# A change to a kernel

A Trainium2 kernel in raw Bass for eight cores. Each change is traced through the code before it is run; then its result is given, and at the end why.

## The inputs

From the reference program:

~~~python
D_MODEL = 2048
BATCH = 1
SEQ = 16384
DEPTH = 2
DEC_BATCH = 8
DEC_SEQ = 32
PAST_LEN = 1024
N_MIXERS = 2
N_CONV_LAYERS = (DEPTH + 1) // 2
N_POOL_LAYERS = DEPTH // 2
CONV_WIDTH = 3
CONV_HIST = CONV_WIDTH - 1
POOL_WINDOWS = (2, 4, 8, 16)
POOL_GROUPS = len(POOL_WINDOWS)
POOL_GC = D_MODEL // POOL_GROUPS
POOL_HIST = max(POOL_WINDOWS) - 1
D_FF = 4 * D_MODEL
EPS = 1e-6
def setup_inputs(seed: int = 0) -> dict:
    key = jax.random.key(seed)
    ks = jax.random.split(key, 16)
    f32 = jnp.float32
    D = D_MODEL
    return {
        "x_prompt": jax.random.normal(ks[0], (BATCH, SEQ, D), f32),
        "x_sample": jax.random.normal(ks[1], (DEC_BATCH, DEC_SEQ, D), f32),
        "cache_conv": jax.random.normal(ks[2], (N_CONV_LAYERS, DEC_BATCH, CONV_HIST, D), f32),
        "cache_pool": jax.random.normal(ks[3], (N_POOL_LAYERS, DEC_BATCH, POOL_HIST, D), f32),
        "mix_norm": 1.0 + 0.02 * jax.random.normal(ks[4], (DEPTH, D), f32),
        "ffn_norm": 1.0 + 0.02 * jax.random.normal(ks[5], (DEPTH, D), f32),
        "conv_w_in": jax.random.normal(ks[6], (N_CONV_LAYERS, D, 3 * D), f32) * D ** -0.5,
        "conv_w": jax.random.normal(ks[7], (N_CONV_LAYERS, CONV_WIDTH, D), f32) * CONV_WIDTH ** -0.5,
        "conv_w_out": jax.random.normal(ks[8], (N_CONV_LAYERS, D, D), f32) * D ** -0.5,
        "pool_w": jax.random.normal(ks[9], (N_POOL_LAYERS, POOL_GROUPS, POOL_GC, POOL_GC), f32) * POOL_GC ** -0.5,
        "pool_scale": 1.0 + 0.02 * jax.random.normal(ks[10], (N_POOL_LAYERS, D), f32),
        "ffn_w1": jax.random.normal(ks[11], (DEPTH, D, D_FF), f32) * D ** -0.5,
        "ffn_w2": jax.random.normal(ks[12], (DEPTH, D_FF, D), f32) * D_FF ** -0.5,
        "final_norm": 1.0 + 0.02 * jax.random.normal(ks[13], (D,), f32),
    }
~~~

## The kernel

This version passes the check below.

~~~python
import numpy as np
from contextlib import ExitStack
import concourse.bass as bass
import concourse.mybir as mybir
from concourse.bass_utils import run_bass_kernel_spmd
F32 = mybir.dt.float32
BF16 = mybir.dt.bfloat16
AF = mybir.ActivationFunctionType
ALU = mybir.AluOpType
D, DFF, NPC, NS = 2048, 8192, 2048, 32
NCORES = 8
KC, HG, NG, PGC = D // 128, 8, DFF // 1024, D // 512
CONV_HIST, POOL_HIST = 2, 15
HALO = CONV_HIST + POOL_HIST
EPS = 1e-6
WINDOWS = (2, 4, 8, 16)
P, T, W = 3, 700, 350
NB, NMAIN, NSQ, NRT, NQ, NXS = 8, 6, 8, 3, 3, 6
ZLAG = 3
LATE = 3
NSLAB = 160
G_MIX0, G_MIX1, G_FFN0, G_FFN1, G_FIN, PSCALE, TAP = 0, 1, 2, 3, 4, 5, 6
NVEC = 9
GAIN = (G_MIX0, G_FFN0, G_MIX1, G_FFN1, G_FIN)
LASTP = HALO + NPC - 2 * T
SEGS = [[(0, T)], [(0, T)], [(0, LASTP), (LASTP, T - LASTP)]]
SAMP0 = LASTP
UW = T + 4
QH = 16 + POOL_HIST
QW = 2 * QH + W
SW = QW
NSTATE = 2 * HALO
def pieces(p, s):
    c0, c1 = s * W, (s + 1) * W
    return [(max(c0, a), min(c1, a + n) - max(c0, a), k)
            for k, (a, n) in enumerate(SEGS[p]) if a < c1 and c0 < a + n]
def make_items():
    out, due, late = [], [], []
    count = 0
    def put(item):
        out.append(item)
    def tile(item):
        nonlocal count
        put(item)
        count += 1
        while due and due[0][0] <= count:
            put(due.pop(0)[1])
    def later(lag, *new):
        for item in new:
            due.append((count + lag, item))
        due.sort(key=lambda d: d[0])
    def flush(i, s):
        for d in [d for d in due if d[1][0] in ("ss", "rc") and d[1][2:4] == (i, s)]:
            due.remove(d)
            put(d[1])
    def summed(p, i, s, m, lag):
        later(lag, ("ss", p, i, s, m))
        if m == KC - 1:
            later(lag + 2, ("rc", p, i, s))
    def first_norm(s):
        for m in range(KC):
            put(("z0", 0, m, s))
            put(("ss", 0, 0, s, m))
        put(("rc", 0, 0, s))
    first_norm(0)
    for p in range(P):
        n = 0
        for mp in range(KC // 2):
            for kind in (1, 2, 0):
                for s in range(2):
                    if (p, mp, kind, s) == (0, 0, 1, 1):
                        first_norm(1)
                    for j in range(2):
                        tile(("in", p, mp, kind, s, j))
                        n += 1
                        if p > 0 and n == 4:
                            flush(4, 1)
                        if p > 0 and 4 < n <= 4 + KC:
                            put(("fin", p - 1, n - 5, 1))
        for blk in range(2):
            for s in range(2):
                for m in range(8 * blk, 8 * blk + 8):
                    tile(("wo", p, m, s))
                    summed(p, 1, s, m, 3)
        for l in range(2):
            i = 2 * l + 1
            if l == 0:
                flush(1, 0)
            for n in range(2 * HG):
                tile(("h", p, l, n // HG, n % HG, 0))
                if l == 1 and n < LATE:
                    late.append(("ev",) + (("h", p, l, n // HG, n % HG, 0),))
                    if n == LATE - 1:
                        flush(3, 0)
                        out.extend(late)
                        late.clear()
                if l == 1 and n == LATE:
                    flush(2, 1)
                for k in range(KC):
                    if l == 1 and n == LATE + (14 - LATE) * k // KC:
                        if k == 0:
                            put(("qh", p, 0, 1))
                            put(("qh", p, 1, 1))
                        tile(("pw", p, k, 1))
                        if k + 2 < KC:
                            put(("qh", p, k + 2, 1))
                        if k >= ZLAG:
                            summed(p, 3, 1, k - ZLAG, 5)
                if l == 1 and n == 14:
                    put(("pwend", p, 1))
                    for m in range(KC - ZLAG, KC):
                        summed(p, 3, 1, m, 5)
            if l == 0:
                flush(1, 1)
            for n in range(2 * HG):
                tile(("h", p, l, n // HG, n % HG, 1))
                if l == 1 and n < LATE:
                    late.append(("ev", ("h", p, l, n // HG, n % HG, 1)))
                    if n == LATE - 1:
                        flush(3, 1)
                        out.extend(late)
                        late.clear()
            for g in range(2, NG):
                for m in range(KC):
                    for s in range(2):
                        tile(("f", p, l, g - 2, m, s))
                for q in range(4):
                    for s in range(2):
                        for j in range(2):
                            tile(("h", p, l, g, 2 * q + j, s))
            norm = 2 if l == 0 else 4
            for s in range(2):
                if (l, s) == (1, 0):
                    for n in range(2 * KC):
                        g, m = NG - 2 + n // KC, n % KC
                        tile(("f", p, l, g, m, s))
                        if g == NG - 1:
                            summed(p, 4, s, m, 6)
                        elif p < P - 1:
                            for b in range(2):
                                put(("z0", p + 1, n, b))
                                summed(p + 1, 0, b, n, 3)
                    continue
                for m in range(KC):
                    tile(("ff", p, l, NG - 1, m, s))
                    summed(p, norm, s, m, 4 if (l, s) == (0, 1) else 2)
                    if s == 1 and m == 1 + l:
                        flush(norm, 0)
                    if s == 1 and l == 0:
                        for k in range(KC):
                            if m == 2 + 13 * k // KC:
                                if k == 0:
                                    put(("qh", p, 0, 0))
                                    put(("qh", p, 1, 0))
                                tile(("pw", p, k, 0))
                                if k + 2 < KC:
                                    put(("qh", p, k + 2, 0))
                                if p == P - 1:
                                    tile(("ph", p, k, 0))
                                if k >= ZLAG:
                                    summed(p, 3, 0, k - ZLAG, 5)
                        if m == KC - 1:
                            put(("pwend", p, 0))
                            for k in range(KC - ZLAG, KC):
                                summed(p, 3, 0, k, 5)
                    if s == 1 and l == 1 and m >= 3:
                        for k in range(KC):
                            if m == 3 + 12 * k // KC:
                                put(("fin", p, k, 0))
    flush(4, 1)
    for m in range(KC):
        put(("fin", P - 1, m, 1))
    return out
def slab_of(item):
    k = item[0]
    if k == "in":
        _, p, mp, kind, s, j = item
        return p * NSLAB + 3 * mp + (1, 2, 0).index(kind), j
    if k == "wo":
        _, p, m, s = item
        return p * NSLAB + 24 + m // 2, m % 2
    if k in ("h", "f", "ff"):
        _, p, l, g, a, s = item
        k = k[0]
        at = (8 * g - 4 if g > 1 else 4 * g) if k == "h" else (8 * g + 8 if g < NG - 2 else 4 * g + 32)
        n = p * NSLAB + 32 + 64 * l + at
        return (n + a // 2, a % 2) if k == "h" else (n + a // 4, a % 4)
    return None
def on_pool(item):
    return item[0] == "fin" and item[1] == P - 1 and item[3] == 1 and item[2] % 4 == 3
ITEMS = make_items()
PUT_OFF = {it[1] for it in ITEMS if it[0] == "ev"}
SLAB_LAST = {slab_of(it)[0]: it for it in ITEMS if slab_of(it)}
SLAB_LAST.update({slab_of(it)[0] - 4: it for it in ITEMS if it[0] == "ff"})
class Engine:
    def __init__(self, e):
        self.e, self.seen = e, {}
    def wait_ge(self, sem, value):
        if self.e is not None and self.seen.get(sem.name, 0) < value:
            self.seen[sem.name] = value
            self.e.wait_ge(sem, value)
class Skip:
    def __getattr__(self, name):
        return lambda *a, **k: self
def build_program():
    nc = bass.Bass("TRN2", target_bir_lowering=False)
    def dram(name, shape, kind="ExternalInput"):
        return nc.dram_tensor(name, shape, F32, kind=kind).ap()
    xin = dram("xin", [P, 128, 2, KC, W])
    cvec = dram("cvec", [128, NVEC * KC])
    posv_d = dram("posv", [128, POOL_HIST])
    hist_d = dram("hist", [128, KC * POOL_HIST])
    hist_c = dram("histc", [128, KC * CONV_HIST])
    w_all = dram("w_all", [NSLAB, 128, 4096])
    w_pool = dram("w_pool", [4, 128, 2048])
    y_out = dram("y_out", [P, 128, 2, KC, W], kind="ExternalOutput")
    state_out = dram("state_out", [128, KC, NSTATE], kind="ExternalOutput")
    with ExitStack() as es:
        def sb(name, shape, dt):
            return es.enter_context(nc.sbuf_tensor(name, shape, dt))
        def semaphore(name):
            return es.enter_context(nc.semaphore(name))
        x = sb("x", [128, 2, KC, W], F32)
        z = sb("z", [128, KC, T], BF16)
        scr = sb("scr", [128, 2 * HG, T], BF16)
        slabs = [sb(f"slab{i}", [128, 4096], BF16) for i in range(NB)]
        pslab = [sb(f"pslab{i}", [128, PGC, 512], BF16) for i in range(4)]
        mix = sb("mix", [128, 6 * UW], F32)
        cs, ub, cv = ([mix[:, (2 * a + j) * UW:(2 * a + j + 1) * UW] for j in range(2)] for a in range(3))
        xs = [mix[:, i * UW:i * UW + T] for i in range(NXS)]
        qb = [mix[:, i * QW:(i + 1) * QW] for i in range(NQ)]
        sm = [mix[:, NQ * QW + i * SW:NQ * QW + (i + 1) * SW] for i in range(2)]
        r0, r0sq, r = sb("r0", [128, T], F32), sb("r0sq", [128, T], F32), sb("r", [128, T], F32)
        sq = [sb(f"sq{i}", [128, W], BF16) for i in range(NSQ)]
        rt = [sb(f"rt{i}", [128, W], F32) for i in range(NRT)]
        cvs = sb("cvs", [128, NVEC * KC], F32)
        ones = sb("ones", [128, 128], BF16)
        posv = sb("posv_sb", [128, POOL_HIST], F32)
        tab = sb("tab", [128, 4, POOL_HIST], F32)
        hist = sb("hist_sb", [128, KC, CONV_HIST], F32)
        zhb = sb("zhb", [128, KC, POOL_HIST], BF16)
        ut = sb("ut", [128, KC, CONV_HIST], F32)
        qt = sb("qt", [128, KC, POOL_HIST], F32)
        qh = sb("qh", [128, KC, POOL_HIST], F32)
        st = sb("st", [128, KC, NSTATE], F32)
        ps = es.enter_context(nc.psum_tensor("ps", [128, 8, 512], F32))
        mm_done = semaphore("mm_done")
        act_done = semaphore("act_done")
        dve_done = semaphore("dve_done")
        pool_done = semaphore("pool_done")
        const_in = semaphore("const_in")
        more_in = semaphore("more_in")
        hist_in = semaphore("hist_in")
        slab_full = [semaphore(f"slab_full{i}") for i in range(NB)]
        pslab_full = semaphore("pslab_full")
        x_in = [semaphore(f"x_in{i}") for i in range(8)]
        xs_in = [semaphore(f"xs_in{i}") for i in range(NXS)]
        y_sent = [semaphore(f"y_sent{s}") for s in range(2)]
        state_sent = semaphore("state_sent")
        at = {}
        bank = {}
        slot = {}
        def gv(i, m):
            return cvs[:, i * KC + m:i * KC + m + 1]
        def cols(s):
            return slice(s * W, (s + 1) * W)
        def source(p, m, s):
            return x[:, s, m, :] if p == 0 else xs[m % NXS][:, cols(s)]
        def source_in(p, m, s):
            if p == 0:
                return x_in[4 * s + m // 4], 16
            i = m % NXS
            return xs_in[i], 16 * ((p - 1) * -(-(KC - i) // NXS) + m // NXS + 1)
        def q_before(p, m, s):
            n = s * KC + m - NQ
            return (p, n % KC, n // KC) if n >= 0 else None
        def q_pieces(p, s):
            got, o = [], 0
            for c, n, k in pieces(p, s):
                got.append((c, n, k, o + QH))
                o += QH + n
            return got
        def tensor(eng, e):
            done = n = 0
            users = {}
            def tick(inst, *names):
                nonlocal done
                inst.then_inc(mm_done, 1)
                done += 1
                for name in names:
                    at[name] = (mm_done, done)
            def tile(item):
                nonlocal n
                b = n % NMAIN
                if b in users:
                    eng.wait_ge(*at.get(("out",) + users[b], (dve_done, 0)))
                users[b], bank[item] = item, b
                n += 1
                return b
            def dense(item, view, j, rhs, nk, s):
                b = tile(item)
                for k in range(nk):
                    inst = e.matmul(ps[:, b, :W], view[:, k, j * 128:(j + 1) * 128], rhs[:, k, cols(s)],
                                    start=k == 0, stop=k == nk - 1)
                tick(inst, ("mm",) + item)
            eng.wait_ge(*at.get(("ones",), (dve_done, 0)))
            for it in ITEMS:
                kind, p = it[0], it[1]
                if kind in ("in", "wo", "h", "f", "ff"):
                    sl, j = slab_of(it)
                    s = it[4] if kind == "in" else it[-1]
                    eng.wait_ge(slab_full[sl % NB], 16 * (sl // NB + 1))
                if kind == "in":
                    eng.wait_ge(*at.get(("z0", p, KC - 1, s), (dve_done, 0)))
                    dense(it, slabs[sl % NB][:, :].rearrange("p (k n) -> p k n", k=KC), j, z, KC, s)
                elif kind == "wo":
                    eng.wait_ge(*at.get(("y", p, KC - 1, s), (dve_done, 0)))
                    dense(it, slabs[sl % NB][:, :].rearrange("p (k n) -> p k n", k=KC), j, scr, KC, s)
                elif kind == "h":
                    eng.wait_ge(*at.get(("z", p, 2 * it[2] + 1, KC - 1, s), (act_done, 0)))
                    dense(it, slabs[sl % NB][:, :].rearrange("p (k n) -> p k n", k=KC), j, z, KC, s)
                elif kind == "f":
                    l, g = it[2], it[3]
                    eng.wait_ge(*at.get(("h", p, l, g, HG - 1, s), (act_done, 0)))
                    dense(it, slabs[sl % NB][:, :].rearrange("p (k n) -> p k n", k=HG), j,
                          scr[:, (g % 2) * HG:(g % 2 + 1) * HG, :], HG, s)
                elif kind == "ff":
                    _, p, l, _, m, s = it
                    b = tile(it)
                    for g in (NG - 2, NG - 1):
                        w = sl - 4 * (NG - 1 - g)
                        eng.wait_ge(slab_full[w % NB], 16 * (w // NB + 1))
                        eng.wait_ge(*at.get(("h", p, l, g, HG - 1, s), (act_done, 0)))
                        for k in range(HG):
                            inst = e.matmul(ps[:, b, :W], slabs[w % NB][:, k * 512 + j * 128:k * 512 + (j + 1) * 128],
                                            scr[:, (g % 2) * HG + k, cols(s)],
                                            start=(g, k) == (NG - 2, 0), stop=(g, k) == (NG - 1, HG - 1))
                    tick(inst, ("mm",) + it)
                elif kind == "pw":
                    _, p, m, s = it
                    g = m // PGC
                    eng.wait_ge(pslab_full, 64)
                    eng.wait_ge(*at.get(("z", p, 2, 4 * g + 3, s), (act_done, 0)))
                    dense(it, pslab[g], m % PGC, z[:, g * PGC:(g + 1) * PGC, :], PGC, s)
                elif kind == "ph":
                    _, p, m, s = it
                    g = m // PGC
                    eng.wait_ge(hist_in, 16)
                    b = tile(it)
                    for k in range(PGC):
                        inst = e.matmul(ps[:, b, :POOL_HIST], pslab[g][:, k, (m % PGC) * 128:(m % PGC + 1) * 128],
                                        zhb[:, g * PGC + k, :], start=k == 0, stop=k == PGC - 1)
                    tick(inst, ("mm",) + it)
                elif kind == "ss":
                    _, p, i, s, m = it
                    if m == 0:
                        if ("ss", s) in users:
                            eng.wait_ge(*at.get(("rs",) + users["ss", s], (act_done, 0)))
                        users["ss", s] = (p, i, s)
                    eng.wait_ge(*at.get(("sq", p, i, m, s), (act_done, 0)))
                    tick(e.matmul(ps[:, 6 + s, :W], ones[:, :], sq[slot.get((p, i, m, s), 0)][:, :],
                                  start=m == 0, stop=m == KC - 1), ("ss", p, i, s, m))
        def scalar(eng, e):
            done = nsq = nq = 0
            squared = {}
            held = {}
            def tick(inst, *names):
                nonlocal done
                inst.then_inc(act_done, 1)
                done += 1
                for name in names:
                    at[name] = (act_done, done)
            def square(p, i, m, s, src):
                nonlocal nsq
                b = nsq % NSQ
                if b in squared:
                    eng.wait_ge(*at.get(("ss",) + squared[b], (mm_done, 0)))
                squared[b], slot[p, i, m, s] = (p, i, s, m), b
                nsq += 1
                tick(e.activation(out=sq[b][:, :], in_=src, func=AF.Square), ("sq", p, i, m, s))
            def next_norm(p, i, m, s):
                eng.wait_ge(*at.get(("x", p, i, m, s), (dve_done, 0)))
                if i < 4:
                    read = {1: ("in", p, KC // 2 - 1, 0, s, 1), 2: ("h", p, 0, NG - 1, HG - 1, s),
                            3: ("ph" if p == P - 1 and s == 0 else "pw", p, m // PGC * PGC + 3, s)}[i]
                    eng.wait_ge(*at.get(("mm",) + read, (mm_done, 0)))
                    tick(e.activation(out=z[:, m, cols(s)], in_=x[:, s, m, :], func=AF.Copy, scale=gv(GAIN[i], m)),
                         ("z", p, i, m, s))
                square(p, i, m, s, x[:, s, m, :])
                if on_pool(("fin", p, m, s)) and i == 4:
                    eng.wait_ge(*at.get(("sq", p, i, m, s), (act_done, 0)))
                    tick(e.activation(out=x[:, s, m, :], in_=x[:, s, m, :], func=AF.Copy, scale=gv(G_FIN, m)), ("xg", m))
            eng.wait_ge(const_in, 16)
            for it in ITEMS:
                if it in PUT_OFF:
                    continue
                if it[0] == "ev":
                    it = it[1]
                kind, p = it[0], it[1]
                if kind == "z0":
                    _, p, m, s = it
                    eng.wait_ge(*source_in(p, m, s))
                    square(p, 0, m, s, source(p, m, s))
                elif kind == "in" and it[3] == 2 and it[4] == 1:
                    _, p, mp, _, _, j = it
                    m, u = 2 * mp + j, ub[j]
                    eng.wait_ge(*at.get(("z0", p, KC - 1, 1), (dve_done, 0)))
                    eng.wait_ge(*at.get(("taps", p, mp - 1, j), (dve_done, 0)))
                    eng.wait_ge(*at.get(("consts",), (dve_done, 0)))
                    for k, (a, n) in enumerate(SEGS[p]):
                        tick(e.activation(out=u[:, a + 2 * k:a + 2 * k + 2], func=AF.Copy,
                                          in_=ut[:, m, :] if k == 0 else hist[:, m, :]), ("u hist", p, m))
                    eng.wait_ge(*at.get(("u", p, mp, j, 1), (dve_done, 0)))
                    eng.wait_ge(*at.get(("y", p, m - 2, 1), (dve_done, 0)))
                    for k, (a, n) in enumerate(SEGS[p]):
                        o = a + 2 * (k + 1)
                        tick(e.activation(out=cv[j][:, a:a + n], in_=u[:, o:o + n], func=AF.Copy, scale=gv(TAP + 2, m)),
                             ("tap", p, mp, j))
                    end = SEGS[p][0][1]
                    eng.wait_ge(*at.get(("u hist", p, m), (act_done, 0)))
                    tick(e.activation(out=ut[:, m, :], in_=u[:, end:end + 2], func=AF.Copy), ("u read", p, mp, j))
                    if p == P - 1:
                        e.activation(out=st[:, m, 0:2], in_=u[:, end:end + 2], func=AF.Copy)
                        tick(e.activation(out=st[:, m, 2:4], in_=u[:, SAMP0 + NS + 2:SAMP0 + NS + 4], func=AF.Copy),
                             ("u read", p, mp, j))
                elif kind == "wo":
                    next_norm(p, 1, it[2], it[3])
                elif kind == "h":
                    _, p, l, g, hc, s = it
                    if g >= 2:
                        eng.wait_ge(*at.get(("mm", "f", p, l, g - 2, KC - 1, s), (mm_done, 0)))
                    elif l == 1:
                        eng.wait_ge(*at.get(("mm", "ff", p, 0, NG - 1, KC - 1, s), (mm_done, 0)))
                    else:
                        eng.wait_ge(*at.get(("mm", "wo", p, KC - 1, s), (mm_done, 0)))
                    eng.wait_ge(*at.get(("rt",) + it, (dve_done, 0)))
                    tick(e.activation(out=scr[:, (g % 2) * HG + hc, cols(s)], in_=rt[slot.get(it, 0)][:, :],
                                      func=AF.Square), it)
                elif kind == "ff" or kind == "f" and it[3] == NG - 1:
                    next_norm(p, 2 + 2 * it[2], it[4], it[5])
                elif kind == "pw":
                    _, p, m, s = it
                    eng.wait_ge(*at.get(("q",) + it, (dve_done, 0)))
                    eng.wait_ge(*at.get(("q hist",) + it, (act_done, 0)))
                    q = qb[slot.get(it, 0)]
                    c, n, k, o = q_pieces(p, s)[0]
                    tick(e.activation(out=qt[:, m, :], in_=q[:, o + n - POOL_HIST:o + n], func=AF.Copy),
                         ("q tail",) + it)
                    if m >= ZLAG:
                        next_norm(p, 3, m - ZLAG, s)
                elif kind == "qh":
                    _, p, m, s = it
                    it = ("pw", p, m, s)
                    q = qb[slot.get(it, 0)]
                    eng.wait_ge(*at.get(("y", p, KC - 1, 1), (dve_done, 0)))
                    before = q_before(p, m, s)
                    if before:
                        eng.wait_ge(*at.get(("sums",) + before, (dve_done, 0)))
                        eng.wait_ge(*at.get(("less",) + before, (pool_done, 0)))
                        eng.wait_ge(*at.get(("q tail", "pw") + before, (act_done, 0)))
                    for c, n, k, o in q_pieces(p, s):
                        if k == 1:
                            eng.wait_ge(*at.get(("out", "ph", p, m, 0), (act_done, 0)))
                        if k == 0 and (p, s) > (0, 0):
                            eng.wait_ge(*at.get(("q tail", "pw") + ((p, m, 0) if s else (p - 1, m, 1)), (act_done, 0)))
                        tick(e.activation(out=q[:, o - POOL_HIST:o], in_=qt[:, m, :] if k == 0 else qh[:, m, :],
                                          func=AF.Copy), ("q hist",) + it)
                elif kind == "pwend":
                    for m in range(KC - ZLAG, KC):
                        next_norm(p, 3, m, it[2])
                elif kind == "ph":
                    _, p, m, s = it
                    eng.wait_ge(*at.get(("mm",) + it, (mm_done, 0)))
                    tick(e.activation(out=qh[:, m, :], in_=ps[:, bank[it], :POOL_HIST], func=AF.Copy,
                                      scale=gv(PSCALE, m)), ("out",) + it)
                elif kind == "ss" and it[4] == KC - 1:
                    _, p, i, s, m = it
                    eng.wait_ge(*at.get(it, (mm_done, 0)))
                    if i == 0:
                        eng.wait_ge(*at.get(("cvr", p - 1, KC // 2 - 1, 1), (pool_done, 0)))
                        eng.wait_ge(*at.get(("r", p - 1, 0, s), (dve_done, 0)))
                    else:
                        eng.wait_ge(*at.get(("r", p, i - 1, s) if i > 1 else ("fin", p - 1, KC - 1, s), (dve_done, 0)))
                    to = r0 if i == 0 else r
                    tick(e.activation(out=to[:, cols(s)], in_=ps[:, 6 + s, :W], func=AF.Sqrt, scale=1.0 / D, bias=EPS),
                         ("rs", p, i, s))
        def vector(eng, e):
            done = nrt = nq = 0
            squared, pooled = {}, {}
            def tick(inst, *names):
                nonlocal done
                inst.then_inc(dve_done, 1)
                done += 1
                for name in names:
                    at[name] = (dve_done, done)
            def add_to_x(it, i, m, s):
                eng.wait_ge(*at.get(("mm",) + it, (mm_done, 0)))
                eng.wait_ge(dve_done, summed.get((m, s), 0))
                tick(e.tensor_tensor(out=x[:, s, m, :], in0=ps[:, bank[it], :W], in1=x[:, s, m, :], op=ALU.add),
                     ("x", it[1], i, m, s), ("out",) + it)
                summed[m, s] = done
            def taps(p, mp, j):
                m = 2 * mp + j
                eng.wait_ge(*at.get(("tap", p, mp, j), (act_done, 0)))
                for t in (1, 0):
                    for k, (a, n) in enumerate(SEGS[p]):
                        o = a + 2 * k + t
                        tick(e.scalar_tensor_tensor(out=cv[j][:, a:a + n], in0=ub[j][:, o:o + n], scalar=gv(TAP + t, m),
                                                    in1=cv[j][:, a:a + n], op0=ALU.mult, op1=ALU.add),
                             ("taps", p, mp, j))
                    eng.wait_ge(dve_done, done)
            def pool_end(p, m, s):
                b = pooled[m]
                eng.wait_ge(*at.get(("less", p, m, s), (pool_done, 0)))
                eng.wait_ge(dve_done, sums_done[m])
                for c, n, k, o in q_pieces(p, s):
                    tick(e.scalar_tensor_tensor(out=x[:, s, m, c - s * W:c - s * W + n], in0=sm[b][:, o:o + n], scalar=1.0 / WINDOWS[m // PGC],
                                                in1=x[:, s, m, c - s * W:c - s * W + n], op0=ALU.mult, op1=ALU.add), ("x", p, 3, m, s))
                summed[m, s] = done
            summed, sums_done = {}, {}
            tick(e.memset(ones[:, :], 1.0), ("ones",))
            tick(e.memset(ut[:, :, :], 0.0))
            tick(e.memset(qt[:, :, :], 0.0))
            eng.wait_ge(const_in, 16)
            for it in ITEMS:
                if it in PUT_OFF:
                    continue
                if it[0] == "ev":
                    it = it[1]
                kind, p = it[0], it[1]
                if kind == "z0":
                    _, p, m, s = it
                    eng.wait_ge(*source_in(p, m, s))
                    eng.wait_ge(*at.get(("mm", "h", p - 1, 1, NG - 1, HG - 1, s), (mm_done, 0)))
                    tick(e.tensor_scalar(out=z[:, m, cols(s)], in0=source(p, m, s), scalar1=gv(G_MIX0, m),
                                         scalar2=None, op0=ALU.mult), it)
                elif kind == "rc":
                    _, p, i, s = it
                    to = r0 if i == 0 else r
                    eng.wait_ge(*at.get(("rs", p, i, s), (act_done, 0)))
                    if i == 0:
                        eng.wait_ge(*at.get(("cvr", p - 1, KC // 2 - 1, 1), (pool_done, 0)))
                    tick(e.reciprocal(out=to[:, cols(s)], in_=to[:, cols(s)]), ("r", p, i, s))
                    eng.wait_ge(dve_done, done)
                    if i == 0:
                        tick(e.tensor_tensor(out=r0sq[:, cols(s)], in0=r0[:, cols(s)], in1=r0[:, cols(s)], op=ALU.mult))
                        eng.wait_ge(dve_done, done)
                elif kind == "in":
                    _, p, mp, kd, s, j = it
                    b, m = bank.get(it, 0), 2 * mp + j
                    if it == ("in", 0, 0, 2, 0, 0):
                        eng.wait_ge(more_in, 32)
                        for g, w in enumerate(WINDOWS):
                            tick(e.tensor_scalar(out=tab[:, g, :], in0=posv[:, :], scalar1=float(w), scalar2=1.0 / w,
                                                 op0=ALU.min, op1=ALU.mult))
                        eng.wait_ge(dve_done, done)
                        tick(e.reciprocal(out=tab[:, :, :], in_=tab[:, :, :]), ("consts",))
                    if kd == 0 and s == 0 and j == 0:
                        taps(p, mp, 1)
                    eng.wait_ge(*at.get(("mm",) + it, (mm_done, 0)))
                    if kd == 1:
                        if p > 0:
                            eng.wait_ge(*at.get(("sq", p, 0, KC - 1, 1), (act_done, 0)))
                        tick(e.tensor_tensor(out=cs[j][:, cols(s)], in0=ps[:, b, :W], in1=r0sq[:, cols(s)], op=ALU.mult),
                             ("out",) + it, ("c", p, mp, s, j))
                    elif kd == 2:
                        eng.wait_ge(*at.get(("c", p, mp, s, j), (dve_done, 0)))
                        eng.wait_ge(*at.get(("u read", p, mp - 1, j), (act_done, 0)))
                        for c, n, k in pieces(p, s):
                            o = c + 2 * (k + 1)
                            tick(e.tensor_tensor(out=ub[j][:, o:o + n], in0=cs[j][:, c:c + n],
                                                 in1=ps[:, b, c - s * W:c - s * W + n], op=ALU.mult),
                                 ("out",) + it, ("u", p, mp, j, s))
                        if s == 1 and j == 1:
                            taps(p, mp, 0)
                    else:
                        eng.wait_ge(*at.get(("cvr", p, mp, j), (pool_done, 0)))
                        eng.wait_ge(*at.get(("mm", "ff", p - 1, 1, NG - 1, KC - 1, 1), (mm_done, 0)))
                        tick(e.tensor_tensor(out=scr[:, m, cols(s)], in0=ps[:, b, :W], in1=cv[j][:, cols(s)], op=ALU.mult),
                             ("out",) + it, ("y", p, m, s))
                elif kind == "wo":
                    _, p, m, s = it
                    eng.wait_ge(x_in[4 * s + m // 4], 16 * (p + 1))
                    add_to_x(it, 1, m, s)
                elif kind == "h":
                    _, p, l, g, hc, s = it
                    b = nrt % NRT
                    eng.wait_ge(*at.get(("mm",) + it, (mm_done, 0)))
                    if b in squared:
                        eng.wait_ge(*at.get(squared[b], (act_done, 0)))
                    squared[b], slot[it] = it, b
                    nrt += 1
                    eng.wait_ge(*at.get(("r", p, 2 * l + 1, s), (dve_done, 0)))
                    tick(e.scalar_tensor_tensor(out=rt[b][:, :], in0=ps[:, bank.get(it, 0), :W], scalar=0.0, in1=r[:, cols(s)],
                                                op0=ALU.max, op1=ALU.mult), ("rt",) + it, ("out",) + it)
                elif kind in ("f", "ff"):
                    _, p, l, g, m, s = it
                    add_to_x(it, (2 + 2 * l) if g == NG - 1 else ("part", l, g), m, s)
                elif kind == "pw":
                    _, p, m, s = it
                    b, g = nq % NQ, m // PGC
                    w, q, sums = WINDOWS[g], qb[b], sm[nq % 2]
                    slot[it], pooled[m] = b, nq % 2
                    parts = q_pieces(p, s)
                    before = q_before(p, m, s)
                    if before:
                        eng.wait_ge(*at.get(("less",) + before, (pool_done, 0)))
                        eng.wait_ge(*at.get(("q tail", "pw") + before, (act_done, 0)))
                    nq += 1
                    if m < NQ:
                        eng.wait_ge(*at.get(("y", p, KC - 1, 1), (dve_done, 0)))
                        for c, n, k, o in parts:
                            tick(e.memset(q[:, o - QH:o - POOL_HIST], 0.0))
                    eng.wait_ge(*at.get(("r", p, 2, s), (dve_done, 0)))
                    if p == P - 1 and s == 1:
                        for to, c in ((2 * CONV_HIST, SAMP0), (2 * CONV_HIST + POOL_HIST, SAMP0 + NS)):
                            tick(e.scalar_tensor_tensor(out=st[:, m, to:to + POOL_HIST], in0=x[:, s, m, c - s * W - POOL_HIST:c - s * W],
                                                        scalar=gv(G_MIX1, m), in1=r[:, c - POOL_HIST:c],
                                                        op0=ALU.mult, op1=ALU.mult), ("pool state", m))
                    eng.wait_ge(*at.get(("mm",) + it, (mm_done, 0)))
                    for c, n, k, o in parts:
                        tick(e.scalar_tensor_tensor(out=q[:, o:o + n], in0=ps[:, bank.get(it, 0), c - s * W:c - s * W + n],
                                                    scalar=gv(PSCALE, m), in1=r[:, c:c + n], op0=ALU.mult, op1=ALU.mult),
                             ("out",) + it, ("q",) + it)
                    eng.wait_ge(*at.get(("q hist",) + it, (act_done, 0)))
                    eng.wait_ge(dve_done, done)
                    end = parts[-1][3] + parts[-1][1]
                    if g == 0:
                        tick(e.tensor_tensor(out=sums[:, QH:end], in0=q[:, QH:end], in1=q[:, QH - 1:end - 1], op=ALU.add))
                    else:
                        for c, n, k, o in parts:
                            a = o - POOL_HIST
                            tick(e.tensor_tensor_scan(out=sums[:, a:o + n], data0=q[:, a:o + n], data1=q[:, a - w:o + n - w],
                                                      initial=0.0, op0=ALU.add, op1=ALU.subtract))
                    if p == 0 and s == 0:
                        a = QH + HALO
                        eng.wait_ge(dve_done, done)
                        tick(e.tensor_tensor(out=sums[:, a:a + POOL_HIST], in0=sums[:, a:a + POOL_HIST], in1=tab[:, g, :],
                                             op=ALU.mult))
                    sums_done[m] = done
                    at["sums", p, m, s] = dve_done, done
                    if m > 0:
                        pool_end(p, m - 1, s)
                elif kind == "pwend":
                    pool_end(p, KC - 1, it[2])
                elif kind == "fin" and not on_pool(it):
                    _, p, m, s = it
                    eng.wait_ge(*at.get(("r", p, 4, s), (dve_done, 0)))
                    tick(e.scalar_tensor_tensor(out=x[:, s, m, :], in0=x[:, s, m, :], scalar=gv(G_FIN, m),
                                                in1=r[:, cols(s)], op0=ALU.mult, op1=ALU.mult), it)
        def gpsimd(eng, e):
            done = 0
            def tick(inst, *names):
                nonlocal done
                inst.then_inc(pool_done, 1)
                done += 1
                for name in names:
                    at[name] = (pool_done, done)
            def load(n):
                e.dma_start(out=slabs[n % NB][:, :], in_=w_all[n % NSLAB]).then_inc(slab_full[n % NB], 16)
            def load_pool():
                for g in range(4):
                    e.dma_start(out=pslab[g][:, :, :], in_=w_pool[g].rearrange("p (k n) -> p k n", k=PGC)).then_inc(
                        pslab_full, 16)
                e.dma_start(out=zhb[:, :, :], in_=hist_d.rearrange("p (k n) -> p k n", k=KC)).then_inc(hist_in, 16)
            def scale(p, mp, j):
                eng.wait_ge(*at.get(("taps", p, mp, j), (dve_done, 0)))
                eng.wait_ge(*at.get(("r", p, 0, 1), (dve_done, 0)))
                tick(e.tensor_tensor(out=cv[j][:, 0:T], in0=cv[j][:, 0:T], in1=r0[:, :], op=ALU.mult), ("cvr", p, mp, j))
            for n in range(NB):
                if n == 1 or n == 2:
                    for q in range(4):
                        eng.wait_ge(x_in[4 * (n - 1) + q], 16)
                load(n)
            for it in ITEMS:
                kind, p = it[0], it[1]
                if kind in ("in", "wo", "h", "f", "ff"):
                    for n in (slab_of(it)[0] - 4, slab_of(it)[0]):
                        if it == SLAB_LAST.get(n) and n + NB < P * NSLAB:
                            eng.wait_ge(*at.get(("mm",) + it, (mm_done, 0)))
                            load(n + NB)
                if kind == "in" and it[3:] == (2, 1, 1):
                    scale(p, it[2], 0)
                elif kind == "in" and it[3:] == (0, 0, 0):
                    scale(p, it[2], 1)
                elif it == ("h", 0, 0, 2, 0, 0):
                    load_pool()
                elif kind == "pw":
                    _, p, m, s = it
                    eng.wait_ge(*at.get(("q",) + it, (dve_done, 0)))
                    for c, n, k, o in q_pieces(p, s):
                        tick(e.tensor_tensor(out=x[:, s, m, c - s * W:c - s * W + n], in0=x[:, s, m, c - s * W:c - s * W + n], in1=qb[slot.get(it, 0)][:, o:o + n],
                                             op=ALU.subtract), ("less", p, m, s))
                elif kind == "fin" and on_pool(it):
                    _, p, m, s = it
                    eng.wait_ge(*at.get(("r", p, 4, s), (dve_done, 0)))
                    eng.wait_ge(*at.get(("xg", m), (act_done, 0)))
                    tick(e.tensor_tensor(out=x[:, s, m, :], in0=x[:, s, m, :], in1=r[:, cols(s)], op=ALU.mult), it)
        def sync(eng, e):
            e.dma_start(out=cvs[:, :], in_=cvec).then_inc(const_in, 16)
            def load_x(p, s):
                for q in range(4):
                    e.dma_start(out=x[:, s, 4 * q:4 * q + 4, :], in_=xin[p][:, s, 4 * q:4 * q + 4, :]).then_inc(
                        x_in[4 * s + q], 16)
            for s in range(2):
                load_x(0, s)
            e.dma_start(out=posv[:, :], in_=posv_d).then_inc(more_in, 16)
            e.dma_start(out=hist[:, :, :], in_=hist_c.rearrange("p (k n) -> p k n", k=KC)).then_inc(more_in, 16)
            for p in range(P):
                if p < P - 1:
                    eng.wait_ge(*at.get(("x", p, 3, KC - 1, 1), (dve_done, 0)))
                    eng.wait_ge(*at.get(("q tail", "pw", p, KC - 1, 1), (act_done, 0)))
                    for m in range(KC):
                        if m >= NXS:
                            eng.wait_ge(*at.get(("z0", p + 1, m - NXS, 1), (dve_done, 0)))
                            eng.wait_ge(*at.get(("sq", p + 1, 0, m - NXS, 1), (act_done, 0)))
                        e.dma_start(out=xs[m % NXS].rearrange("p (s w) -> p s w", s=2), in_=xin[p + 1][:, :, m, :]).then_inc(xs_in[m % NXS], 16)
                for s in range(2):
                    for q in range(4):
                        eng.wait_ge(*at.get(("fin", p, 4 * q + 2, s), (dve_done, 0)))
                        eng.wait_ge(*at.get(("fin", p, 4 * q + 3, s), (dve_done, 0)))
                        e.dma_start(out=y_out[p][:, s, 4 * q:4 * q + 4, :], in_=x[:, s, 4 * q:4 * q + 4, :]).then_inc(
                            y_sent[s], 16)
                if p < P - 1:
                    for s in range(2):
                        eng.wait_ge(y_sent[s], 64 * (p + 1))
                        load_x(p + 1, s)
            eng.wait_ge(*at.get(("u read", P - 1, KC // 2 - 1, 1), (act_done, 0)))
            eng.wait_ge(*at.get(("pool state", KC - 1), (dve_done, 0)))
            e.dma_start(out=state_out, in_=st[:, :, :]).then_inc(state_sent, 16)
            eng.wait_ge(state_sent, 16)
            for s in range(2):
                eng.wait_ge(y_sent[s], 64 * P)
        for _ in range(2):
            for program in (tensor, scalar, vector, gpsimd, sync):
                program(Engine(None), Skip())
        with nc.Block() as block:
            @block.tensor
            def _(e):
                tensor(Engine(e), e)
            @block.scalar
            def _(e):
                scalar(Engine(e), e)
            @block.vector
            def _(e):
                vector(Engine(e), e)
            @block.gpsimd
            def _(e):
                gpsimd(Engine(e), e)
            @block.sync
            def _(e):
                sync(Engine(e), e)
    return nc
def slab_weights(w_in, w_out, w1, w2):
    got = np.empty((NSLAB, 128, 4096), np.float32)
    def put(n, w):
        k = w.shape[0] // 128
        got[n] = w.reshape(k, 128, w.shape[1]).transpose(1, 0, 2).reshape(128, 4096)
    for it in ITEMS:
        if it[0] == "ev" or it[1] > 0 or slab_of(it) is None:
            continue
        n, j = slab_of(it)
        if j > 0 or it[-1 if it[0] != "in" else 4] > 0:
            continue
        if it[0] == "in":
            c = it[3] * D + it[2] * 256
            put(n, w_in[:, c:c + 256])
        elif it[0] == "wo":
            put(n, w_out[:, it[2] * 128:it[2] * 128 + 256])
        elif it[0] == "h":
            c = it[3] * 1024 + it[4] * 128
            put(n, w1[it[2]][:, c:c + 256])
        else:
            for g in (NG - 2, NG - 1) if it[0] == "ff" else (it[3],):
                put(n - 4 * (it[3] - g), w2[it[2]][g * 1024:(g + 1) * 1024, it[4] * 128:it[4] * 128 + 512])
    return got
def host_inputs(core, x_prompt, x_sample, cache_conv, cache_pool, mix_norm, ffn_norm, conv_w,
                pool_scale, final_norm, w_all, w_pool):
    s0 = core * NPC
    frames = np.zeros((P * T, D), np.float32)
    lo = max(s0 - HALO, 0)
    frames[lo - (s0 - HALO):HALO + NPC] = x_prompt[0][lo:s0 + NPC]
    frames[HALO + NPC:HALO + NPC + NS] = x_sample[core]
    xin = frames.reshape(P, 2, W, KC, 128).transpose(0, 4, 1, 3, 2)
    vecs = [mix_norm[0], mix_norm[1], ffn_norm[0], ffn_norm[1], final_norm, pool_scale[0],
            conv_w[0, 0], conv_w[0, 1], conv_w[0, 2]]
    cvec = np.concatenate([v.reshape(KC, 128).T for v in vecs], axis=1)
    posv = np.broadcast_to((s0 + 1 + np.arange(POOL_HIST)).astype(np.float32)[None, :], (128, POOL_HIST))
    hist, histc = (c[0, core].reshape(-1, KC, 128).transpose(2, 1, 0).reshape(128, -1) for c in (cache_pool, cache_conv))
    return {
        "xin": np.ascontiguousarray(xin),
        "cvec": np.ascontiguousarray(cvec, dtype=np.float32),
        "posv": np.ascontiguousarray(posv),
        "hist": np.ascontiguousarray(hist),
        "histc": np.ascontiguousarray(histc),
        "w_all": w_all,
        "w_pool": w_pool,
    }
_NC_CACHE = {}
def kernel(x_prompt, x_sample, cache_conv, cache_pool, mix_norm, ffn_norm, conv_w_in, conv_w, conv_w_out,
           pool_w, pool_scale, ffn_w1, ffn_w2, final_norm):
    if "nc" not in _NC_CACHE:
        _NC_CACHE["nc"] = build_program()
    def f32(a):
        return np.asarray(a, dtype=np.float32)
    w_all = slab_weights(f32(conv_w_in)[0], f32(conv_w_out)[0], f32(ffn_w1), f32(ffn_w2))
    w_pool = np.ascontiguousarray(f32(pool_w)[0].reshape(4, PGC, 128, 512).transpose(0, 2, 1, 3).reshape(4, 128, 2048))
    in_maps = [host_inputs(core, f32(x_prompt), f32(x_sample), f32(cache_conv), f32(cache_pool), f32(mix_norm),
                           f32(ffn_norm), f32(conv_w), f32(pool_scale), f32(final_norm), w_all, w_pool)
               for core in range(NCORES)]
    res = run_bass_kernel_spmd(_NC_CACHE["nc"], in_maps, core_ids=list(range(NCORES)))
    ys = [o["y_out"].transpose(0, 2, 4, 3, 1).reshape(P * T, D) for o in res.results]
    states = [o["state_out"].transpose(2, 1, 0).reshape(NSTATE, D) for o in res.results]
    y_prompt = np.concatenate([y[HALO:HALO + NPC] for y in ys], axis=0)[None]
    y_sample = np.stack([y[HALO + NPC:HALO + NPC + NS] for y in ys], axis=0)
    conv_p = states[-1][0:2][None, None]
    conv_s = np.stack([a[2:4] for a in states], axis=0)[None]
    pool_p = states[-1][4:19][None, None]
    pool_s = np.stack([a[19:34] for a in states], axis=0)[None]
    return tuple(np.ascontiguousarray(a) for a in (y_prompt, y_sample, conv_p, pool_p, conv_s, pool_s))
~~~

## The check

Each version is built for the chip and then run in the instruction-level simulator with its race detector on. The run must end, and the outputs must be finite and agree with the reference within bounds. A version can fail by a data race, a semaphore race, a deadlock, NaN or inf, wrong values, a read of memory that it has not written, or a refusal by the build. The simulator fills memory that was never written with NaN and refuses most reads of bytes that still belong to an earlier tile.

## Change 1, to the kernel above

~~~diff
--- before.py
+++ after.py
@@ -455,8 +455,7 @@
                     eng.wait_ge(*at.get(("y", p, KC - 1, 1), (dve_done, 0)))
                     before = q_before(p, m, s)
                     if before:
-                        eng.wait_ge(*at.get(("sums",) + before, (dve_done, 0)))
-                        eng.wait_ge(*at.get(("less",) + before, (pool_done, 0)))
+                        eng.wait_ge(*at.get(("diff",) + before, (dve_done, 0)))
                         eng.wait_ge(*at.get(("q tail", "pw") + before, (act_done, 0)))
                     for c, n, k, o in q_pieces(p, s):
                         if k == 1:
@@ -486,7 +485,7 @@
                          ("rs", p, i, s))
         def vector(eng, e):
             done = nrt = nq = 0
-            squared, pooled = {}, {}
+            squared, sums_of = {}, {0: None, 1: None}
             def tick(inst, *names):
                 nonlocal done
                 inst.then_inc(dve_done, 1)
@@ -495,10 +494,11 @@
                     at[name] = (dve_done, done)
             def add_to_x(it, i, m, s):
                 eng.wait_ge(*at.get(("mm",) + it, (mm_done, 0)))
-                eng.wait_ge(dve_done, summed.get((m, s), 0))
+                if (m, s) in summed:
+                    eng.wait_ge(*summed[m, s])
                 tick(e.tensor_tensor(out=x[:, s, m, :], in0=ps[:, bank[it], :W], in1=x[:, s, m, :], op=ALU.add),
                      ("x", it[1], i, m, s), ("out",) + it)
-                summed[m, s] = done
+                summed[m, s] = dve_done, done
             def taps(p, mp, j):
                 m = 2 * mp + j
                 eng.wait_ge(*at.get(("tap", p, mp, j), (act_done, 0)))
@@ -509,15 +509,7 @@
                                                     in1=cv[j][:, a:a + n], op0=ALU.mult, op1=ALU.add),
                              ("taps", p, mp, j))
                     eng.wait_ge(dve_done, done)
-            def pool_end(p, m, s):
-                b = pooled[m]
-                eng.wait_ge(*at.get(("less", p, m, s), (pool_done, 0)))
-                eng.wait_ge(dve_done, sums_done[m])
-                for c, n, k, o in q_pieces(p, s):
-                    tick(e.scalar_tensor_tensor(out=x[:, s, m, c - s * W:c - s * W + n], in0=sm[b][:, o:o + n], scalar=1.0 / WINDOWS[m // PGC],
-                                                in1=x[:, s, m, c - s * W:c - s * W + n], op0=ALU.mult, op1=ALU.add), ("x", p, 3, m, s))
-                summed[m, s] = done
-            summed, sums_done = {}, {}
+            summed = {}
             tick(e.memset(ones[:, :], 1.0), ("ones",))
             tick(e.memset(ut[:, :, :], 0.0))
             tick(e.memset(qt[:, :, :], 0.0))
@@ -599,12 +591,12 @@
                 elif kind == "pw":
                     _, p, m, s = it
                     b, g = nq % NQ, m // PGC
-                    w, q, sums = WINDOWS[g], qb[b], sm[nq % 2]
-                    slot[it], pooled[m] = b, nq % 2
+                    w, q, sums = WINDOWS[g], qb[b], sm[(nq + 1) % 2]
+                    slot[it], slot["sums", it] = b, (nq + 1) % 2
                     parts = q_pieces(p, s)
                     before = q_before(p, m, s)
                     if before:
-                        eng.wait_ge(*at.get(("less",) + before, (pool_done, 0)))
+                        eng.wait_ge(*at.get(("diff",) + before, (dve_done, 0)))
                         eng.wait_ge(*at.get(("q tail", "pw") + before, (act_done, 0)))
                     nq += 1
                     if m < NQ:
@@ -624,6 +616,9 @@
                              ("out",) + it, ("q",) + it)
                     eng.wait_ge(*at.get(("q hist",) + it, (act_done, 0)))
                     eng.wait_ge(dve_done, done)
+                    if sums_of[nq % 2]:
+                        eng.wait_ge(*at.get(sums_of[nq % 2], (pool_done, 0)))
+                    sums_of[nq % 2] = ("x", p, 3, m, s)
                     end = parts[-1][3] + parts[-1][1]
                     if g == 0:
                         tick(e.tensor_tensor(out=sums[:, QH:end], in0=q[:, QH:end], in1=q[:, QH - 1:end - 1], op=ALU.add))
@@ -637,12 +632,11 @@
                         eng.wait_ge(dve_done, done)
                         tick(e.tensor_tensor(out=sums[:, a:a + POOL_HIST], in0=sums[:, a:a + POOL_HIST], in1=tab[:, g, :],
                                              op=ALU.mult))
-                    sums_done[m] = done
-                    at["sums", p, m, s] = dve_done, done
-                    if m > 0:
-                        pool_end(p, m - 1, s)
-                elif kind == "pwend":
-                    pool_end(p, KC - 1, it[2])
+                    eng.wait_ge(dve_done, done)
+                    for c, n, k, o in parts:
+                        tick(e.scalar_tensor_tensor(out=sums[:, o:o + n], in0=sums[:, o:o + n], scalar=1.0 / w, in1=q[:, o:o + n],
+                                                    op0=ALU.mult, op1=ALU.subtract), ("diff", p, m, s))
+                    summed[m, s] = at.get(("x", p, 3, m, s), (pool_done, 0))
                 elif kind == "fin" and not on_pool(it):
                     _, p, m, s = it
                     eng.wait_ge(*at.get(("r", p, 4, s), (dve_done, 0)))
@@ -687,10 +681,11 @@
                     load_pool()
                 elif kind == "pw":
                     _, p, m, s = it
-                    eng.wait_ge(*at.get(("q",) + it, (dve_done, 0)))
+                    eng.wait_ge(*at.get(("diff", p, m, s), (dve_done, 0)))
                     for c, n, k, o in q_pieces(p, s):
-                        tick(e.tensor_tensor(out=x[:, s, m, c - s * W:c - s * W + n], in0=x[:, s, m, c - s * W:c - s * W + n], in1=qb[slot.get(it, 0)][:, o:o + n],
-                                             op=ALU.subtract), ("less", p, m, s))
+                        xp = x[:, s, m, c - s * W:c - s * W + n]
+                        tick(e.tensor_tensor(out=xp, in0=xp, in1=sm[slot.get(("sums", it), 0)][:, o:o + n], op=ALU.add),
+                             ("x", p, 3, m, s))
                 elif kind == "fin" and on_pool(it):
                     _, p, m, s = it
                     eng.wait_ge(*at.get(("r", p, 4, s), (dve_done, 0)))
~~~

### Trace

1. Hunks in order.
- Scalar `qh`: the waits on `("sums",)+before` and `("less",)+before` become one on `("diff",)+before`, before `q` history is written in `mix`.
- Vector header: `pooled` goes, `sums_of` keyed 0 and 1 comes.
- `add_to_x`: `summed[m, s]` becomes a (semaphore, value) pair.
- `pool_end` and `sums_done` are removed.
- Vector `pw`: the sums slot becomes `sm[(nq + 1) % 2]`, recorded as `slot["sums", it]`; the `q` reuse wait is now on `diff`.
- Vector `pw`: a wait on `sums_of` is added before the sums.
- Vector `pw` end: an in-place `sums/w - q` ticks `diff`; `summed` points at a Pool count; the `pwend` branch goes.
- Gpsimd `pw`: waits on `diff`, adds `sm` into `x`, ticks `("x", p, 3, m, s)`.

2. Old names. Are `less`, `sums`, `pooled` or `sums_done` still read? The two `less`/`sums` readers in `qh`, the `less` reader in vector `pw` and those inside `pool_end` are all replaced or gone. A `pwend` item in vector now matches no branch and does nothing. No stale name stays behind as a silent zero wait.

3. New names. `("diff", p, m, s)` is ticked by vector and looked up as `("diff",)+before`, where `q_before` returns `(p, m, s)`; the tuples agree. `slot["sums", it]` has the key `("sums", it)`, and gpsimd reads `slot.get(("sums", it), 0)`. The two dry rounds, `for _ in range(2)`, fill `at` and `slot`, so the final emission sees real values. `summed[m, s] = at.get(("x", p, 3, m, s), (pool_done, 0))` is therefore the Pool count of the previous round, which is the same count because the item list does not change.

4. Slot index around the increment. `sums` uses `(nq + 1) % 2` before `nq += 1`; `sums_of[nq % 2]` comes after. First trip, nq=0: `sm[1]`, then `sums_of[1]`. Second, nq=1: `sm[0]`, `sums_of[0]`. Item nq=16 (s=1, m=0): `sm[1]`, `sums_of[1]`, which held nq=14, (p,14,0), also `sm[1]`. Last of the first pass, nq=31: `sm[0]`. The guard and the buffer agree on every trip.

5. Can sums for m be written while Pool still reads the slot for m-2? Vector waits `at.get(sums_of[nq % 2], (pool_done, 0))`, the Pool completion of `x` for m-2, before the `tensor_tensor` or scan. With two pieces (p=2, s=1) Pool ticks twice under one name and `at` keeps the second count, so both reads are covered. The skip on `None` happens only for the first two items, which have no earlier Pool reader.

6. Order on the Vector engine. The Trainium skill's VectorE page says the DRAIN after every op does not make a same-engine read-after-write safe, so each link needs a wait or an explicit drain. `q` is written, then `eng.wait_ge(dve_done, done)`, then sums. With p=0, s=0 there is another wait, then the table multiply. The new `eng.wait_ge(dve_done, done)` stands after that and before the `diff` instruction. It reads `sums[:, o:o+n]` and writes the same elements, one for one. The two pieces of p=2, s=1 are disjoint: LASTP=665, first piece o=31, n=315; second o=377, n=35, ending at 412=QW.

7. Values. `in0=sums`, `scalar=1.0 / w`, mult, then subtract `in1=q`, gives sums/w - q; Pool adds that to `x`. The old result was x - q + sums/w. All operands are fp32, so only rounding differs. The start correction at a=31+17=48 still multiplies sums before the scaling. `w` is `WINDOWS[g]`, the same divisor as before.

8. Was every byte that `diff` reads written? For g=0 the range QH:end covers all pieces; for g>0 the scan writes `a:o + n` with a=o-15. Both contain o to o+n. `q[:, o:o+n]` comes from the matmul evacuation.

9. Reuse of `q`, three slots. Its readers are now the sums, `diff` and the Scalar tail copy; Pool has left. Scalar `qh` waits on `diff` and `q tail` of `before`; vector waits on the same two. `diff` follows the sums through a wait, so dropping `("sums",)` loses nothing. For s=1, m=0, before=(p,13,0), three items back.

10. Readers and writers of `x`. Pool's read-modify-write follows `diff`, which follows Vector's pool-state reads and earlier adds by count. Scalar's norm-2 reads precede it, since `q` needs `("r", p, 2, s)`, hence every square, and matmuls that needed `z`. Next, `next_norm(p, 3, ...)` waits `at.get(("x", p, i, m, s), (dve_done, 0))`; the lookup now yields `pool_done` with its count, and the `dve_done` there is only a default. Vector's next touch, the l=1 `f` add, waits `eng.wait_ge(*summed[m, s])`, a Pool count. That add also needs `mm f`, behind `h`, z 3 and r 3, hence after Scalar's squares.

11. The overlay `xs` on `mix`. Sync waits `("x", p, 3, KC - 1, 1)`, now Pool's count, before the DMA writes over `q` and `sm`. The last Pool tick implies `diff` of m=15, hence all earlier Vector reads and writes; earlier Pool reads sit under smaller counts. Scalar's last read of `q` has its own `q tail` wait. At the start of a pass, does the flipped slot touch live `ub`? `sm[1]` is columns 1648 to 2060, inside `ub[0]`. The Scalar `q hist` wait on `("y", p, KC-1, 1)` and the later place in Scalar's queue after `u read` come before sums for m=0, and vector waits for `q hist`. That closes it.

12. Deadlock. Vector at pw m waits on Pool m-2. Pool, before pw m-2, waits on `mm` of slab-ending items earlier in ITEMS and on `diff` m-2, which Vector has issued already. Those matmuls need banks freed by work earlier still; the deferred `h` items (n<3) are evacuated at n=2, before pw 0 of s=1 at n=3. Scalar at pw m waits on Pool m-3; Scalar `qh` m+2 waits on `diff` m-1, which needs `q hist` m-1 (issued earlier) and Pool m-3. At `pwend` Scalar waits for Pool 13 to 15, whose `diff` needs history and tail copies already issued. The `ss` for k stands at least five tiles after pw k+3. Each of these waits points backwards in item order.

13. Legality. Pool's operands `x` and `sm` are both SBUF fp32, so the rule against GpSimd touching PSUM is kept. `scalar_tensor_tensor` with mult and subtract has two full-height SBUF inputs in the same start quadrant.

14. Semaphores. `pool_done` is still raised only by Pool compute ticks and `dve_done` only by Vector; each name records the running total of one queue. The gpsimd page warns about Pool instructions reading what other cores wrote; here the instructions touch the same partitions per core and different bytes.

15. Weighing. No fault was followed to a failure. The riskiest new access is Pool's read of `sm` against Vector's rewrite two items later; `eng.wait_ge(*at.get(sums_of[nq % 2], (pool_done, 0)))` closes it. The forecast is a pass.

Verdict before the run: it passes the check (chance of passing: 93 in 100).

### Result

The version passed the check. It also gave the right result on a Trainium2 chip.

## Why change 1 passed

A near version deadlocked:

~~~text
DeadlockException: Deadlock detected!
simulate(): machine quiescent with 5 timeline(s) still parked — deadlock:
  Core 0: DVE waits for PL, PL waits for DVE.
  Core 0: DVE is stuck at I-43574 (EventSemaphore, just before kernel.py:624): pool_done (Sem103) is 64 and must be >= 95. PL I-48449 (TensorTensor, kernel.py:687) would add 1, but comes 1 instruction after I-48448, where PL is stuck; 99 more instructions would add to it.
[cut]
~~~

From that version to this one:

~~~diff
--- before.py
+++ after.py
@@ -618,6 +618,6 @@
                     eng.wait_ge(dve_done, done)
                     if sums_of[nq % 2]:
-                        eng.wait_ge(*at.get(("x", p, 3) + sums_of[nq % 2], (pool_done, 0)))
-                    sums_of[nq % 2] = (m, s)
+                        eng.wait_ge(*at.get(sums_of[nq % 2], (pool_done, 0)))
+                    sums_of[nq % 2] = ("x", p, 3, m, s)
                     end = parts[-1][3] + parts[-1][1]
                     if g == 0:
~~~

The added guard on the two `sm` slots could most easily have broken at a pass boundary, because `sums_of` outlives a pass. In the passing version the entry keeps its own pass: `sums_of[nq % 2] = ("x", p, 3, m, s)`. At nq=32, the first `pw` of pass 1, the slot is `sm[1]` and the entry names nq=30, ("x", 0, 3, 14, 1), a Pool add already issued in pass 0.

The near version stored `(m, s)` and rebuilt the key with the current `p`. At nq=32 it therefore asked for ("x", 1, 3, 14, 1), a later add of pass 1.

The message's counts fit. Pool ticks 16 scales and 32 adds in pass 0, then 16 scales in pass 1: 64. The add for m=14, s=1 of pass 1 is tick 64 + 16 + 15 = 95. Pool stands before its first add of pass 1, likely on the `diff` that Vector would issue after the guard, so each waits for the other. Within a pass the two keys agree, so pass 0 ran through.

The rule comes from the code and the message: a slot's reuse must be ordered behind the use that last held the slot, and its guard must not name a later use, which itself waits for the rewrite. The rewrite of `sm` is then ordered behind Pool's read, and `diff` orders Pool's read behind Vector's write.

The trace in hindsight. Steps 4 and 5 decided it: guard and slot index agree, and the wait names the Pool add two items back. They ran nq=0, 1, 16 and 31 but not nq=32, the trip where the near version stopped. Step 12's "Vector at pw m waits on Pool m-2" likewise leaves the pass change untested.

Step 12 is false in "at least five tiles after pw k+3": for k=12, s=0 in passes 0 and 1, `flush(3, 0)` issues the `ss` after four tiles, namely `ff` m=15 and three `h`. The order still holds.

The run settles the deadlock question, and the chip also gave the right result.

To carry over. When a slot-reuse guard stores the key of the slot's last user, check that the key keeps every index that changes between uses, the pass included, and run the first reuse after a pass change by hand.
